# A change to a kernel

A Trainium2 kernel in raw Bass. Each change is traced through the code before it is run; then its result is given, and at the end why.

## The inputs

From the reference program:

~~~python
D_MODEL = 1024
BATCH = 1
SEQ = 256
DEPTH = 2
N_MIXERS = 2
N_RET_LAYERS = (DEPTH + N_MIXERS - 1) // N_MIXERS
N_SB_LAYERS = DEPTH // N_MIXERS
PLE_DIM = 256
D_FF = 2816
FFN_RES_WEIGHT = 0.5
RET_HEADS = 4
RET_DK = D_MODEL // RET_HEADS
RET_QK = RET_HEADS * RET_DK
RET_DV = 2 * RET_DK
RET_V = RET_HEADS * RET_DV
RET_IN = 2 * RET_QK + 2 * RET_V
RET_CHUNK = 128
ROPE_BASE = 10000.0
GN_EPS = 1e-5
SB_HEADS = 8
SB_DH = D_MODEL // SB_HEADS
SB_WIDTH = SB_HEADS * SB_DH
SB_IN = 3 * SB_WIDTH
SB_BLOCK = 128
N_NORMS = 8
RMS_EPS = 1e-6
CONV_WIDTH = D_MODEL
CONV_K = 3
N_HEADS = 16
HEAD_DIM = D_MODEL // N_HEADS
ATTN_WIDTH = N_HEADS * HEAD_DIM
MOBA_BLOCK = 256
MOBA_TOPK = 3
Q_CHUNK = 64
N_CONV_LAYERS = (DEPTH + 1) // 2
N_ATTN_LAYERS = DEPTH // 2
EPS = 1e-6
NEG = -1e30
_drawn_inputs = setup_inputs
def setup_inputs(seed=0):
    out = dict(first_inputs(seed))
    for name, value in second_inputs(seed + 1).items():
        if name != "x":
            out[name + "_2"] = value
    return out
def setup_inputs(seed=0):
    import zlib
    import numpy as np
    out = dict(_drawn_inputs(seed))
    spreads = {}
    factors = {'norm_g_2': 5.584, 'q_norm_g_2': 8.0, 'k_norm_g_2': 8.0}
    for name, (base, spread) in spreads.items():
        noise = np.random.default_rng([zlib.crc32(name.encode()), seed]).standard_normal(out[name].shape)
        drawn = base * np.exp(spread * noise) if base else spread * noise
        out[name] = __import__('jax').numpy.asarray(drawn.astype(out[name].dtype))
    for name, factor in factors.items():
        out[name] = (out[name] * factor).astype(out[name].dtype)
    return out
~~~

## The kernel

This version passes the check below. Parts that the changes do not touch are left out, as marked.

~~~python
from contextlib import ExitStack
import numpy as np
import concourse.bass as bass
from concourse import mybir
F32 = mybir.dt.float32
F32R = mybir.dt.float32r
I32 = mybir.dt.int32
ACT = mybir.ActivationFunctionType
ALU = mybir.AluOpType
AX_X = mybir.AxisListType.X
P = 128
SEQ = 256
NT = SEQ // P
D = 1024
DC = D // P
COLS = 512
# ... lines 17 to 22 stand in the diff
FI = F // FB
FC = F // P
# ... lines 25 to 28 left out
MH, MDH = 16, 64
NEG = -1e30
TWO_PI = 2.0 * np.pi
UPAD = SEQ + 2
# ... lines 33 to 35 left out
RW_QK, RW_QKR, RW_QKT, RW_V, RW_G = 0, 1024, 2048, 3072, 4096
RW_P, RW_Y, RW_GN, RW_DECAY, RW_ROPE = 5120, 5504, 6528, 7040, 7296
# ... lines 38 to 47 stand in the diff
           ("tri", P), ("ones", P), ("dist", 384)]
CONST_AT = {}
# ... lines 50 to 54 left out
def constants():
    c = np.zeros((P, CONST_COLS), np.float32)
    r = np.arange(P)
    def put(name, a):
        lo, hi = CONST_AT[name]
# ... lines 60 to 95 left out
        self.slots = n * per_block if kind == "in" else n
        self.groups = 2 * n if kind == "in" else 4
        self.window = 0 if kind == "in" else (4 if n == 8 else 6)
def make_plan():
    phases, slot, group, used, act, dve = {}, 0, 0, 0, BANKS, BANKS
    release = {}
    for row in phase_list():
        p = Phase(*row)
        p.slot0, p.group0, p.act0, p.dve0 = slot, group, act, dve
# ... lines 105 to 112 left out
        slot += p.slots
        group += p.groups
        act += p.act * p.groups
        dve += p.dve * p.groups
# ... lines 117 to 122 stand in the diff
    return sum(k for _, k in Y_WRITES[:at])
def ret_turned(head, i, y=False):
# ... lines 125 to 139 left out
        at = order.index(q)
# ... lines 141 to 145 left out
def build(nc, x, p_in, positions, norm_gains, ffn_w_gate, ffn_w_up, ffn_w_down, ret_w_in, ret_gn_gain,
          ret_w_out, sb_w_in, sb_w_out, ple_w_gate, ple_w_proj, norm_g_2, conv_w_in_2, conv_w_2,
          conv_w_out_2, attn_w_in_2, q_norm_g_2, k_norm_g_2, attn_w_out_2, consts, out):
    with ExitStack() as ctx:
# ... lines 150 to 157 left out
        x_hi = sb("x_hi", [P, DC, SEQ], F32R)
        x_lo = sb("x_lo", [P, DC, SEQ], F32R)
        y_hi = sb("y_hi", [P, FC, SEQ], F32R)
# ... lines 161 to 163 left out
        post_gain = sb("post_gain", [P, D])
        fg = sb("fg", [P, NT, 2, COLS])
# ... lines 166 to 168 left out
        ident = sb("ident", [P, P])
        gains_a = sb("gains_a", [P, P])
        gains_b = sb("gains_b", [P, 42])
        neg_half = sb("neg_half", [P, 16])
        stat = sb("stat", [P, 136])
        work = sb("work", [P, WORK])
        sums = [ctx.enter_context(nc.psum_tensor(f"sums{i}", [P, COLS], F32)) for i in range(BANKS)]
        turn = [ctx.enter_context(nc.psum_tensor(f"turn{i}", [P, COLS], F32)) for i in range(4)]
# ... lines 177 to 194 left out
        act_read, dve_read = sem("act_read"), sem("dve_read")
# ... lines 196 to 201 left out
        x_hi_made, x_lo_made = sem("x_hi_made"), sem("x_lo_made")
# ... lines 203 to 205 left out
        y_hi_made, y_lo_made = sem("y_hi_made"), sem("y_lo_made")
        p_turned, p_hi_made, p_lo_made = sem("p_turned"), sem("p_hi_made"), sem("p_lo_made")
        gated, gated_sq, fg_made = sem("gated"), sem("gated_sq"), sem("fg_made")
        trig_step, trig_made, angle_made = sem("trig_step"), sem("trig_made"), sem("angle_made")
        out_sent = sem("out_sent")
        mx = {n: sem("mx_" + n) for n in (
            "roped", "rope_step", "turned", "flat", "scores", "weights", "mixed", "stats", "gn_r",
            "gn_step", "gate", "y", "y_step")}
        sbs = {n: sem("sb_" + n) for n in ("turned", "flat", "z", "log", "act_step", "dve_step", "loss", "rem", "a", "o")}
# ... lines 215 to 221 stand in the diff
        pre_gain = {}
        for name, (layer, j) in {"start": (0, 0), "down0": (0, 2), "ret_out": (0, 4), "down1": (0, 6),
                                 "ple_gate0": (1, 0), "down2": (1, 2), "sb_out": (1, 4), "down3": (1, 6)}.items():
            pre_gain[name] = gains_a[:, (layer * 8 + j) * 8:(layer * 8 + j) * 8 + 8]
        pre_gain["ple_gate1"] = gains_b[:, 0:8]
# ... lines 227 to 230 left out
        def lin(value, step, j):
            return value if j is None else j * step + value
        def wait_slot_free(eng, n, j=None):
            if n >= RING:
                kind, value = RELEASE[n - RING]
                if kind == "used":
# ... lines 237 to 242 stand in the diff
                if n >= RAW:
                    sp.wait_ge(lo_made, lin(n - RAW + 1, RING, j))
                for dst, src in parts:
                    sp.dma_start(dst, src).then_inc(raw_loaded[n % RAW], 16)
# ... lines 247 to 286 left out
            def in_weights(name, w, cols, between=None):
                ph = PHASES[name]
                for b, col in enumerate(cols):
                    if b == 2 and between:
                        between()
                    for s in range(ph.per_block):
                        plain(ph.slot0 + b * ph.per_block + s, w, SC * s, col)
# ... lines 294 to 329 left out
            for layer in range(2):
# ... lines 331 to 339 left out
                in_weights(f"ple_proj{layer}", ple_w_proj[layer], [0, COLS])
                out_weights(f"ple_gate{layer}", ple_w_gate[layer], lambda: load_post(f"ple_gate{layer}"))
            in_weights("conv_in", conv_w_in_2[0], [i * D + COLS * half for half in range(2) for i in (1, 2, 0, 3)])
            out_weights("conv_out", conv_w_out_2[0])
            def load_dist():
# ... lines 345 to 351 stand in the diff
                sp.dma_start(out[0, t * P:(t + 1) * P, :], h[:, t, :]).then_inc(out_sent, 16)
            sp.wait_ge(out_sent, 16 * NT)
        @block.tensor
        def _(pe):
            def products(bank, t, n, j, c0, hi, lo, first, last, sign):
                pe.wait_ge(lo_made, lin(n + 1, RING, j))
                rows = slice(t * P, (t + 1) * P)
                for c in range(SC):
# ... lines 360 to 363 left out
                    mm = pe.matmul(bank[:, :], b, wh, start=False, stop=(last and c == SC - 1), skip_group_check=True)
                if sign is not None:
                    mm.then_inc(sign, 1)
            def wait_bank(ph, m, j=None, start=None):
                if j is None:
                    pe.wait_ge(act_read, reads_before(ph, m, True))
                    pe.wait_ge(dve_read, reads_before(ph, m, False))
# ... lines 371 to 381 stand in the diff
                    if hook and s == per - 2:
                        hook()
            def turn_h(b, t):
                for q in range(2):
                    if b == 0:
                        pe.wait_ge(x_loaded, 16 * NT)
                    else:
                        pe.wait_ge(h_new, 4 * (b - 1) + 2 * t + q + 1)
                    for c in range(4):
                        mm = pe.transpose(turn[2 * t + q][:, c * P:(c + 1) * P],
                                          h[:, t, (4 * q + c) * P:(4 * q + c + 1) * P], ident[:, :])
                    mm.then_inc(h_turned, 1)
            def wait_x(b, t):
                pe.wait_ge(x_lo_made, 4 * b + 2 * t + 2)
# ... lines 396 to 404 stand in the diff
                ph = PHASES[name]
                ws = ph.slots - ph.window
# ... lines 407 to 418 left out
                for s in range(ws):
                    for t in range(NT):
                        part(s, t)
                    if s in hooks:
                        hooks[s]()
# ... lines 424 to 432 stand in the diff
                        mm = pe.transpose(turn[0][:, c * SEQ + t * P:c * SEQ + (t + 1) * P],
                                          work[:, 512 + t * FB + c * P:512 + t * FB + (c + 1) * P], ident[:, :])
# ... lines 435 to 444 stand in the diff
                        pe.wait_ge(dve_read, lin(ph.dve0 + 2 * s + 2, 4, j))
                        turn_hidden(s)
                        group(ph, 3 + 2 * s, x_hi, x_lo, j)
                def last_hidden():
                    pe.wait_ge(dve_read, ph.dve0 + 2 * FI)
                    turn_hidden(FI - 1)
                    if f % 2:
                        pe.wait_ge(p_loaded, 32 * (f // 2 + 1))
                        for c in range(2):
                            for t in range(NT):
                                mm = pe.transpose(turn[1][:, c * SEQ + t * P:c * SEQ + (t + 1) * P],
                                                  work[:, 1024 + 256 * t + c * P:1024 + 256 * t + (c + 1) * P], ident[:, :])
                        mm.then_inc(p_turned, 1)
                def rows(count):
                    return lambda: pe.wait_ge(y_lo_made, count)
# ... lines 460 to 468 left out
            def ret_turn_qk(hd):
                pe.wait_ge(mx["roped"], 2 * hd + 2)
                pe.wait_ge(y_lo_made, y_base("ret") + 2 * hd)
                for i in range(2):
                    for c in range(2):
                        for t in range(NT):
                            mm = pe.transpose(turn[i][:, c * SEQ + t * P:c * SEQ + (t + 1) * P],
# ... lines 476 to 478 left out
            def ret_scores(hd):
# ... lines 480 to 484 left out
                for kb in range(2):
                    lo = kb * P
                    for c in range(2):
                        mm = pe.matmul(turn[2][:, kb * SEQ:kb * SEQ + SEQ - lo], k[:, c, lo:lo + P], q[:, c, lo:SEQ],
# ... lines 489 to 498 left out
            def ret_turn_y(hd):
                pe.wait_ge(mx["y"], 2 * hd + 2)
                for i in range(2):
                    for c in range(2):
                        for t in range(NT):
                            mm = pe.transpose(turn[i][:, c * SEQ + t * P:c * SEQ + (t + 1) * P],
# ... lines 505 to 507 left out
            hooks = {}
# ... lines 509 to 530 left out
            def sb_turn(which, half, base):
                pe.wait_ge(act_read, PHASES["sb_in"].act0 + base)
                for i in range(2):
                    for hd in range(2):
                        for t in range(NT):
                            mm = pe.transpose(turn[2 * which + i][:, hd * SEQ + t * P:hd * SEQ + (t + 1) * P],
# ... lines 537 to 539 left out
            def sb_z(hd):
                half, k = hd // 4, hd % 4
                pe.wait_ge(sbs["flat"], 4 * half + 4)
                qT = work[:, SW_QT + k * SEQ:SW_QT + (k + 1) * SEQ]
                kT = work[:, SW_KT + k * SEQ:SW_KT + (k + 1) * SEQ]
# ... lines 545 to 571 left out
            hooks = {
# ... lines 573 to 580 left out
            out_proj("sb_out", 6, y_hi, y_lo,
                     {0: lambda: pe.wait_ge(y_lo_made, yb2 + 4), 4: lambda: pe.wait_ge(y_lo_made, yb2 + 6),
                      6: lambda: pe.wait_ge(y_lo_made, yb2 + 8)},
# ... lines 584 to 586 left out
            def cv_turn(which, half):
                pe.wait_ge(cv["mul"], 4 * half + 2 * which + 2)
                if half:
                    pe.wait_ge(cv["flat"], 2) if which == 0 else pe.wait_ge(cv["y"], 4)
                for i in range(2):
                    for c in range(2):
                        for t in range(NT):
                            at = (CW_C if which == 0 else CW_B) + t * 512 + (2 * i + c) * P
# ... lines 595 to 601 stand in the diff
                      6: lambda: pe.wait_ge(y_lo_made, yb3 + 8)}, {1: lambda: cv_turn(1, 1)})
# ... lines 603 to 608 stand in the diff
                            mm = pe.transpose(turn[2 * which + i][:, c * SEQ + t * P:c * SEQ + (t + 1) * P],
                                              work[:, at + t * 512 + (2 * i + c) * P:at + t * 512 + (2 * i + c + 1) * P],
                                              ident[:, :])
# ... lines 612 to 623 stand in the diff
            def mb_turn_p(hd):
# ... lines 625 to 674 stand in the diff
            pool.wait_ge(const_made, 1)
            step = [0]
            def rsqrt(dst, src, tmp, scale, eps, sign):
                k = src.shape[-1]
                pool.tensor_scalar(tmp, src, scale, eps, ALU.mult, ALU.add).then_inc(pool_step, 1)
                step[0] += 1
                pool.wait_ge(pool_step, step[0])
                pool.tensor_tensor(dst, tmp, neg_half[:, 0:k], ALU.pow).then_inc(sign, 1)
# ... lines 683 to 714 left out
        def _(act):
# ... lines 716 to 726 left out
            def split_to(n):
                while split_next[0] < min(n, SLOTS):
                    split(split_next[0])
                    split_next[0] += 1
            def x_part(b, t):
# ... lines 732 to 735 left out
                act.wait_ge(h_new, 4 * (b - 1) + 2 * t + 2) if b else act.wait_ge(x_loaded, 16 * NT)
                squared(h_squared, 2 * b + t + 1)
                act.activation(junk[:, :], h[:, t, :], ACT.Square, accum_out=h_sq[:, t:t + 1]).then_inc(h_squared, 1)
            def squares(name, t):
                ph = PHASES[name]
                for n in range(2):
                    act.wait_ge(sums_done, ph.group0 + 2 * t + n + 1)
                    squared(act_read, ph.act0 + 2 * t + n + 1)
                    act.activation(junk[:, 0:COLS], sums[(ph.group0 + 2 * t + n) % BANKS][:, :], ACT.Square,
                                   accum_out=f_sq[:, 2 * t + n:2 * t + n + 1]).then_inc(act_read, 1)
            def out_phase(name, b, late, read):
                ph = PHASES[name]
                base, free = ph.slot0, ph.slot0 + ph.slots - ph.window + RING
                split_to(min(base + RING + 1, free))
                for fn in late:
                    fn()
# ... lines 752 to 760 stand in the diff
                act.wait_ge(sums_done, ph.group0 + m + 1)
                kw = dict(scale=r_in[:, m % 2:m % 2 + 1]) if scaled else {}
                act.activation(dst, sums[(ph.group0 + m) % BANKS][:, :], func, **kw).then_inc(act_read, 1)
# ... lines 764 to 767 left out
            def ffn(f, b):
                ph = PHASES[f"ffn_in{f}"]
                def silu(m, j=None):
# ... lines 771 to 774 left out
                    act.activation(work[:, t * FB:(t + 1) * FB], sums[(ph.group0 + m) % BANKS][:, 0:FB], ACT.Silu,
                                   scale=r_in[:, t:t + 1]).then_inc(act_read, 1)
# ... lines 777 to 818 left out
            for hd in range(RH):
                m = 6 * hd
                for t in range(NT):
# ... lines 822 to 825 left out
                    dst = work[:, RW_QK + t * 512:RW_QK + (t + 1) * 512]
# ... lines 827 to 918 left out
            s0 = ph.slot0
# ... lines 920 to 958 left out
            def cv_y_hi(half):
                for c in range(4):
                    act.wait_ge(cv["y"], 4 * half + c + 1)
                    act.activation(y_hi[:, 4 * half + c, :], work[:, CW_Y + c * SEQ:CW_Y + (c + 1) * SEQ],
                                   ACT.Copy).then_inc(y_hi_made, 1)
            for m in range(16):
                half, i, t = m // 8, (m % 8) // 2, m % 2
                if half and t == 0:
# ... lines 967 to 982 stand in the diff
            out_phase("conv_out", 9, [lambda: cv_y_hi(1)], None)
            ph = PHASES["moba_in"]
            b = 9
            start(ph, b)
            for t in range(NT):
                act.wait_ge(r_in_made, 2 * b + t + 1)
# ... lines 989 to 1007 stand in the diff
                    act.activation(sm[:, 0:2], sm[:, 0:2], ACT.Copy, scale=-(MDH ** -0.5)).then_inc(mb["negmax"], 1)
                    act.wait_ge(mb["negmax"], hd + 1)
                    for t in range(NT):
# ... lines 1011 to 1047 stand in the diff
            def split(n, j=None):
                dve.wait_ge(hi_made, lin(n + 1, RING, j))
# ... lines 1050 to 1052 left out
            def split_to(n):
                while split_next[0] < min(n, SLOTS):
                    split(split_next[0])
                    split_next[0] += 1
# ... lines 1057 to 1068 left out
            def gain_rows(name, t):
                ph = PHASES[name]
                dve.wait_ge(post_loaded, 16 * (post_order.index(name) + 1))
                for n in range(2):
                    dve.wait_ge(act_read, ph.act0 + 2 * t + n + 1)
                    dve.tensor_tensor(fg[:, t, n, :], sums[(ph.group0 + 2 * t + n) % BANKS][:, :],
                                      post_gain[:, n * COLS:(n + 1) * COLS], ALU.mult).then_inc(dve_read, 1)
            def add_normed(name, b, t, ready):
                ready()
                dve.wait_ge(r_post_made, 2 * post_order.index(name) + t + 1)
                for q in range(2):
                    dve.scalar_tensor_tensor(out=h[:, t, q * COLS:(q + 1) * COLS], in0=fg[:, t, q, :],
                                             scalar=r_post[:, t:t + 1], in1=h[:, t, q * COLS:(q + 1) * COLS],
                                             op0=ALU.mult, op1=ALU.add).then_inc(h_new, 1)
            def out_phase(name, b, late, first, then):
                ph = PHASES[name]
                base, free = ph.slot0, ph.slot0 + ph.slots - ph.window + RING
                split_to(min(base + RING + 1, free))
                for fn in late:
                    fn()
# ... lines 1089 to 1099 stand in the diff
                out_phase(name, b, late, lambda t: gain_rows(name, t),
                          lambda t: add_normed(name, b, t, lambda: dve.wait_ge(dve_read, ph.dve0 + 2 * t + 2)))
# ... lines 1102 to 1105 left out
            def ffn(f, b):
                ph = PHASES[f"ffn_in{f}"]
                def hidden(m, j=None):
                    t = m % 2
                    dve.wait_ge(act_read, lin(ph.act0 + m + 1, 4, j))
# ... lines 1111 to 1142 left out
            def angles():
                dve.wait_ge(c_loaded, 16 * 4)
                steps = [0]
                def step(ins):
                    steps[0] += 1
                    ins.then_inc(trig_step, 1)
                    dve.wait_ge(trig_step, steps[0])
# ... lines 1150 to 1229 left out
            def y_lo_of(bank, base, k, width=2):
                dve.wait_ge(y_hi_made, base)
                dve.tensor_tensor(y_lo[:, k:k + width, :], bank.rearrange("p (c t) -> p c t", c=width),
                                  y_hi[:, k:k + width, :].bitcast(F32), ALU.subtract).then_inc(y_lo_made, 1)
# ... lines 1234 to 1278 left out
            s0 = ph.slot0
# ... lines 1280 to 1302 left out
            ffn(3, 6)
            ple(1, 7)
# ... lines 1305 to 1346 stand in the diff
                def then(t):
                    for n in range(2):
                        dve.wait_ge(sums_done, ph.group0 + 2 * t + n + 1)
                        cols = slice(n * COLS, (n + 1) * COLS)
# ... lines 1351 to 1357 stand in the diff
            def mb_norm(which, half):
                k = 2 * half + which
                at = (MW_Q, MW_K)[which]
# ... lines 1361 to 1367 stand in the diff
                    mb_steps[0] += 1
                    dve.wait_ge(mb["sq_step"], mb_steps[0])
                    dve.tensor_reduce(qk_sq[:, 8 * t:8 * t + 8], sq.rearrange("p (h d) -> p h d", h=8), AX_X, ALU.add).then_inc(mb["sq"], 1)
                for t in range(NT):
                    rows = work[:, at + t * 512:at + (t + 1) * 512].rearrange("p (h d) -> p h d", h=8)
                    dve.wait_ge(mb["r"], k + 1)
                    dve.tensor_tensor(rows, rows, qk_r[:, 8 * t:8 * t + 8].unsqueeze(2).to_broadcast([P, 8, MDH]),
                                      ALU.mult).then_inc(mb["normed"], 1)
            def mb_finish(hd):
                half = hd // 8
# ... lines 1378 to 1394 stand in the diff
                    dve.wait_ge(mask_loaded, 32)
                    dve.wait_ge(mb["s"], hd + 1)
                    if hd >= 2:
                        dve.wait_ge(mb["pt"], hd - 1)
                    dve.scalar_tensor_tensor(out=work[:, at:at + 384], in0=work[:, MW_DIST:MW_DIST + 384],
                                             scalar=-slope * MDH ** 0.5, in1=turn[hd % 2][:, 0:384],
                                             op0=ALU.mult, op1=ALU.add).then_inc(mb["t"], 1)
# ... lines 1402 to 1434 stand in the diff
INPUTS = ["x", "p", "positions", "norm_gains", "ffn_w_gate", "ffn_w_up", "ffn_w_down", "ret_w_in", "ret_gn_gain",
          "ret_w_out", "sb_w_in", "sb_w_out", "ple_w_gate", "ple_w_proj", "norm_g_2", "conv_w_in_2", "conv_w_2",
          "conv_w_out_2", "attn_w_in_2", "q_norm_g_2", "k_norm_g_2", "attn_w_out_2"]
# ... lines 1438 to 1451 left out
~~~

## The check

Each version is built for the chip and then run in the instruction-level simulator with its race detector on. The run must end, and the outputs must be finite and agree with the reference within bounds. A version can fail by a data race, a semaphore race, a deadlock, NaN or inf, wrong values, a read of memory that it has not written, or a refusal by the build. The simulator fills memory that was never written with NaN and refuses most reads of bytes that still belong to an earlier tile. The race detector takes semaphore waits and drains, with what follows from them, as order. Queue order serves between TensorE's matmuls and transposes, except in the row-tile case below; on another engine it does not order a compute instruction's write after an earlier compute instruction's read, whatever the distance. It also counts as data races, when nothing orders them, two engines on one PSUM bank and 32-partition quadrant, reads included; two matmuls from different row tiles of one tiling mode into one bank and quadrant; and two Pool instructions in which different Q7 cores both read or both write the same 16 partitions, the cores being counted from each operand's start partition. A wait on an engine's compute instruction covers its earlier compute instructions. Most reads of SBUF or PSUM bytes last written under another tensor's name are refused, padding included.

## Change 1, to the kernel above

~~~diff
--- before.py
+++ after.py
@@ -17,6 +17,7 @@
 SC = 2
 RING = 8
 RAW = 4
+TURN_AHEAD = 2
 BANKS = 4
 F = 2816
 FB = 256
@@ -38,10 +39,9 @@
 SW_QK, SW_V, SW_QT, SW_KT, SW_HEAD = 0, 1024, 2048, 3072, 4096
 SW_MASK, SW_NEG, SW_TRI, SW_ONES = 7168, 7552, 7936, 8064
 CW_C, CW_X, CW_B, CW_Z, CW_U = 0, 1024, 2048, 3072, 4096
-CW_TMP = CW_U + 4 * UPAD
-CW_Y = CW_TMP + 512
-MW_Q, MW_V, MW_Z, MW_QT, MW_KT, MW_HEAD = 0, 1024, 2048, 3072, 4096, 5120
-MW_DIST, MW_K, MW_SQ = 6700, 7084, 8108
+CW_Y = CW_U + 4 * UPAD
+MW_Q, MW_K, MW_V, MW_Z, MW_QT, MW_KT = 0, 1024, 2048, 3072, 4096, 5120
+MW_HEAD, MW_DIST, MW_SQ = 6144, 7680, 8064
 AW_FREQ, AW_POS, AW_ANGLE, AW_K, AW_KH = 1536, 1664, 1792, 2048, 2304
 WORK = 8700
 _WIDTHS = [("ident", P), ("inv_freq", P), ("decay", RH * SEQ), ("sb_mask", 384), ("sb_neg", 384),
@@ -117,6 +117,7 @@
         phases[p.name] = p
     return phases, release, slot
 PHASES, RELEASE, SLOTS = make_plan()
+MOBA_BLOCKS = [(0, 0), (1, 0), (0, 1), (1, 1), (2, 0), (2, 1), (3, 0), (3, 1)]
 Y_WRITES = [("ffn0", FI), ("ret", 2 * RH), ("ffn1", FI), ("ffn2", FI), ("sb", SH), ("ffn3", FI), ("conv", DC), ("moba", 4)]
 def y_base(name):
     at = [n for n, _ in Y_WRITES].index(name)
@@ -215,7 +216,7 @@
         cv = {n: sem("cv_" + n) for n in ("mul", "turned", "flat", "step", "y", "pad")}
         mb = {n: sem("mb_" + n) for n in (
             "sq", "sq_step", "r", "normed", "turned", "flat", "s", "t", "max", "negmax", "exp",
-            "pt", "pt_flat", "o", "recip", "y", "y_turned")}
+            "pt", "pt_flat", "o", "recip", "rows", "gated", "y_turned")}
         block = ctx.enter_context(nc.Block())
         boundaries = ["start", "down0", "ret_out", "down1", "ple_gate0", "down2", "sb_out", "down3",
                       "ple_gate1", "conv_out"]
@@ -237,6 +238,16 @@
                     eng.wait_ge(slot_used, lin(value, 6, j))
                 else:
                     eng.wait_ge(sums_done, lin(value, 4, j))
+        def mb_transposed(half):
+            if half == 0:
+                return work[:, MW_QT:MW_QT + 1024], work[:, MW_KT:MW_KT + 1024]
+            rows = fg[:, :, :, :].rearrange("p t q n -> p (t q n)")
+            return rows[:, 0:1024], rows[:, 1024:2048]
+        def mb_values(half):
+            rows = post_gain[:, :] if half else work[:, MW_V:MW_V + 1024]
+            return rows.rearrange("p (t n) -> p t n", t=2)
+        def mb_y_bank(half, i):
+            return turn[0] if (half, i) == (1, 1) else turn[3]
         @block.sync
         def _(sp):
             def load_slot(n, parts, j=None):
@@ -345,7 +356,7 @@
                 sp.wait_ge(cv["y"], DC)
                 sp.dma_start(work[:, MW_DIST:MW_DIST + 384],
                              consts[:, CONST_AT["dist"][0]:CONST_AT["dist"][1]]).then_inc(mask_loaded, 16)
-            in_weights("moba_in", attn_w_in_2[0], [i * D + COLS * half for half in range(2) for i in range(4)], load_dist)
+            in_weights("moba_in", attn_w_in_2[0], [i * D + COLS * half for i, half in MOBA_BLOCKS], load_dist)
             out_weights("moba_out", attn_w_out_2[0])
             for t in range(NT):
                 sp.wait_ge(h_new, 4 * len(boundaries) - 4 + 2 * t + 2)
@@ -371,11 +382,13 @@
                 else:
                     pe.wait_ge(act_read, lin(ph.act0 + ph.act * (m - 3), 4 * ph.act, j))
                     pe.wait_ge(dve_read, lin(ph.dve0 + ph.dve * (m - 3), 4 * ph.dve, j))
-            def group(ph, m, hi, lo, j=None, hook=None):
+            def group(ph, m, hi, lo, j=None, hook=None, new_x=None):
                 wait_bank(ph, m, j)
                 t, per = m % 2, ph.per_block
                 for s in range(per):
                     n = ph.slot0 + (m // 2) * per + s
+                    if new_x is not None:
+                        pe.wait_ge(x_lo_made, 4 * new_x + 2 * t + (2 * s) // per + 1)
                     last = s == per - 1
                     sign = sums_done if last else (slot_used if t == 1 else None)
                     products(sums[(ph.group0 + m) % BANKS], t, n, j, SC * s, hi, lo, s == 0, last, sign)
@@ -396,9 +409,8 @@
             def in_proj(name, b, hooks):
                 ph = PHASES[name]
                 for m in range(ph.groups):
-                    if m < 2:
-                        wait_x(b, m)
-                    group(ph, m, x_hi, x_lo, hook=(lambda: turn_h(b, 1)) if m == 0 else None)
+                    group(ph, m, x_hi, x_lo, hook=(lambda: turn_h(b, 1)) if m == 0 else None,
+                          new_x=b if m < 2 else None)
                     if m in hooks:
                         hooks[m]()
             def out_proj(name, b, hi, lo, waits, hooks):
@@ -424,9 +436,9 @@
                 for s in range(ws, ph.slots):
                     part(s, 0)
                 for s in range(ws, ph.slots):
+                    if s == ph.slots - TURN_AHEAD and b is not None:
+                        turn_h(b, 0)
                     part(s, 1)
-                    if s == ph.slots - 2 and b is not None:
-                        turn_h(b, 0)
             def turn_hidden(i):
                 for c in range(2):
                     for t in range(NT):
@@ -435,10 +447,8 @@
                 mm.then_inc(hid_turned, 1)
             def ffn(f, b):
                 ph = PHASES[f"ffn_in{f}"]
-                wait_x(b, 0)
-                group(ph, 0, x_hi, x_lo, hook=lambda: turn_h(b, 1))
-                wait_x(b, 1)
-                group(ph, 1, x_hi, x_lo)
+                group(ph, 0, x_hi, x_lo, hook=lambda: turn_h(b, 1), new_x=b)
+                group(ph, 1, x_hi, x_lo, new_x=b)
                 with pe.Fori(0, (FI - 1) // 2) as j:
                     for s in range(2):
                         group(ph, 2 + 2 * s, x_hi, x_lo, j)
@@ -595,7 +605,7 @@
                             mm = pe.transpose(turn[2 * which + i][:, c * SEQ + t * P:c * SEQ + (t + 1) * P],
                                               work[:, at:at + P], ident[:, :])
                     mm.then_inc(cv["turned"], 1)
-            in_proj("conv_in", 8, {4: lambda: cv_turn(0, 0), 8: lambda: cv_turn(1, 0), 12: lambda: cv_turn(0, 1)})
+            in_proj("conv_in", 8, {5: lambda: cv_turn(0, 0), 9: lambda: cv_turn(1, 0), 13: lambda: cv_turn(0, 1)})
             yb3 = y_base("conv")
             out_proj("conv_out", 9, y_hi, y_lo,
                      {0: lambda: pe.wait_ge(y_lo_made, yb3 + 4), 4: lambda: pe.wait_ge(y_lo_made, yb3 + 6),
@@ -603,6 +613,8 @@
             def mb_turn(which, half):
                 at = (MW_Q, MW_K)[which]
                 pe.wait_ge(mb["normed"], 4 * half + 2 * which + 2)
+                if half:
+                    pe.wait_ge(mb["flat"], 2 * which + 2)
                 for i in range(2):
                     for c in range(2):
                         for t in range(NT):
@@ -612,12 +624,13 @@
                     mm.then_inc(mb["turned"], 1)
             def mb_scores(hd):
                 half, k = hd // 8, hd % 8
-                pe.wait_ge(mb["flat"], 4 * half + 4)
-                if k >= 2:
+                pe.wait_ge(mb["flat"], 8 if half else 6)
+                if hd >= 2:
                     pe.wait_ge(mb["t"], hd - 1)
                 c, r = k // 2, slice((k % 2) * MDH, (k % 2 + 1) * MDH)
-                qT = work[r, MW_QT + c * SEQ:MW_QT + (c + 1) * SEQ]
-                kT = work[r, MW_KT + c * SEQ:MW_KT + (c + 1) * SEQ]
+                q, k_t = mb_transposed(half)
+                qT = q[r, c * SEQ:(c + 1) * SEQ]
+                kT = k_t[r, c * SEQ:(c + 1) * SEQ]
                 b = turn[hd % 2]
                 pe.matmul(b[:, 0:P], qT[:, 0:P], kT[:, 0:P], start=True, stop=True, skip_group_check=True)
                 pe.matmul(b[:, P:384], qT[:, P:SEQ], kT[:, 0:SEQ], start=False, stop=True, skip_group_check=True).then_inc(mb["s"], 1)
@@ -625,50 +638,56 @@
                 pe.wait_ge(mb["exp"], 2 * hd + 2)
                 if hd:
                     pe.wait_ge(mb["pt_flat"], hd)
+                else:
+                    pe.wait_ge(mb["flat"], 8)
                 at = MW_HEAD + (hd % 2) * 768
                 for c in range(3):
                     mm = pe.transpose(turn[2][:, c * P:(c + 1) * P], work[:, at + c * P:at + (c + 1) * P], ident[:, :])
                 mm.then_inc(mb["pt"], 1)
             def mb_mix(hd):
+                half = hd // 8
                 pe.wait_ge(mb["pt_flat"], hd + 1)
-                if hd % 8:
-                    pe.wait_ge(mb["y"], 2 * hd)
+                pe.wait_ge(act_read, PHASES["moba_in"].act0 + 10 + 2 * half)
                 at = MW_HEAD + (hd % 2) * 768 + 384
-                v = work[:, MW_V:MW_V + 1024].rearrange("p (t n) -> p t n", t=2)
+                v = mb_values(half)
                 cols = slice((hd % 8) * MDH, (hd % 8 + 1) * MDH)
-                b = turn[3]
+                b = turn[hd % 2][:, 384:512]
                 pe.matmul(b[:, 0:MDH], work[:, at:at + P], v[:, 0, cols], start=True, stop=True, skip_group_check=True)
                 pe.matmul(b[:, MDH:2 * MDH], work[:, at + P:at + 2 * P], v[:, 0, cols], start=False, stop=False, skip_group_check=True)
                 pe.matmul(b[:, MDH:2 * MDH], work[:, at + 2 * P:at + 3 * P], v[:, 1, cols], start=False, stop=True,
                           skip_group_check=True).then_inc(mb["o"], 1)
-            def mb_stage(half, k):
+            def mb_stage(k):
                 for i, fn in ((0, mb_scores), (2, mb_mix), (1, mb_turn_p)):
-                    if 0 <= k - i < 4:
+                    if 0 <= k - i < MH // 2:
                         for hd in range(2):
-                            fn(8 * half + 2 * (k - i) + hd)
-            def mb_turn_y(half):
-                pe.wait_ge(mb["y"], 16 * half + 16)
-                for i in range(2):
-                    for c in range(2):
-                        for t in range(NT):
-                            mm = pe.transpose(turn[i][:, c * SEQ + t * P:c * SEQ + (t + 1) * P],
-                                              work[:, MW_Z + t * 512 + (2 * i + c) * P:MW_Z + t * 512 + (2 * i + c + 1) * P],
-                                              ident[:, :])
-                    mm.then_inc(mb["y_turned"], 1)
+                            if fn is mb_mix and k - i >= MH // 2 - 2:
+                                pe.wait_ge(mb["t"], MH)
+                                pe.wait_ge(mb["rows"], 2 * (2 * (k - i) + hd) - 2)
+                            fn(2 * (k - i) + hd)
+            def mb_turn_y(half, i):
+                pe.wait_ge(mb["gated"], 2 * half + 2)
+                bank = mb_y_bank(half, i)
+                if (half, i) == (0, 0):
+                    pe.wait_ge(mb["flat"], 8)
+                elif (half, i) != (1, 1):
+                    pe.wait_ge(y_lo_made, y_base("moba") + 2 * half + i)
+                at = (MW_Q, MW_K)[half]
+                for c in range(2):
+                    for t in range(NT):
+                        mm = pe.transpose(bank[:, c * SEQ + t * P:c * SEQ + (t + 1) * P],
+                                          work[:, at + t * 512 + (2 * i + c) * P:at + t * 512 + (2 * i + c + 1) * P],
+                                          ident[:, :])
+                mm.then_inc(mb["y_turned"], 1)
             yb4 = y_base("moba")
-            hooks = {2: lambda: mb_turn(0, 0), 4: lambda: mb_turn(1, 0), 12: lambda: mb_turn_after(0), 13: lambda: mb_turn_after(1)}
-            hooks.update({5 + k: lambda k=k: mb_stage(0, k) for k in range(6)})
-            hooks[11] = lambda: mb_turn_y(0)
-            hooks.update({14 + k: lambda k=k: mb_stage(1, k) for k in range(2)})
-            def mb_turn_after(which):
-                pe.wait_ge(y_lo_made, yb4 + 2)
-                mb_turn(which, 1)
+            hooks = {3: lambda: mb_turn(0, 0), 5: lambda: mb_turn(1, 0), 7: lambda: mb_turn(0, 1),
+                     8: lambda: (mb_turn(1, 1), mb_stage(0)),
+                     14: lambda: (mb_stage(6), mb_turn_y(0, 0)), 15: lambda: (mb_stage(7), mb_turn_y(0, 1))}
+            hooks.update({8 + k: lambda k=k: mb_stage(k) for k in range(1, 6)})
             in_proj("moba_in", 9, hooks)
-            out_hooks = {k: lambda k=k: mb_stage(1, k + 2) for k in range(3)}
-            out_hooks[3] = lambda: (mb_stage(1, 5), mb_turn_y(1))
             out_proj("moba_out", None, y_hi, y_lo,
-                     {0: lambda: pe.wait_ge(y_lo_made, yb4 + 2), 4: lambda: pe.wait_ge(y_lo_made, yb4 + 3),
-                      6: lambda: pe.wait_ge(y_lo_made, yb4 + 4)}, out_hooks)
+                     {0: lambda: pe.wait_ge(y_lo_made, yb4 + 1), 2: lambda: pe.wait_ge(y_lo_made, yb4 + 2),
+                      4: lambda: pe.wait_ge(y_lo_made, yb4 + 3), 6: lambda: pe.wait_ge(y_lo_made, yb4 + 4)},
+                     {0: lambda: mb_stage(8), 1: lambda: mb_stage(9), 3: lambda: (mb_turn_y(1, 0), mb_turn_y(1, 1))})
         @block.gpsimd
         def _(pool):
             pool.memset(neg_half[:, :], -0.5).then_inc(const_made, 1)
@@ -752,9 +771,9 @@
                 split_to(free)
                 if read:
                     read(0)
+                split_to(base + ph.slots + 4)
                 if b is not None:
                     x_part(b, 0)
-                split_to(base + ph.slots + 4)
                 if read:
                     read(1)
             def copy_rows(ph, m, dst, func=ACT.Copy, sign=None, scaled=True):
@@ -967,16 +986,16 @@
                     act.wait_ge(cv["turned"], 2 if i < 2 else 4)
                 at = (CW_C, CW_X, CW_B, CW_Z)[i] + t * 512
                 copy_rows(ph, m, work[:, at:at + 512], ACT.Silu if i == 3 else ACT.Copy)
-                if m in (4, 12):
+                if m in (5, 13):
                     for k in range(2):
                         act.wait_ge(cv["turned"], 4 * half + k + 1)
                         if half:
-                            act.wait_ge(cv["y"], 4)
+                            act.wait_ge(cv["step"], 12)
                         else:
                             act.wait_ge(cv["pad"], 1)
                         act.activation(work[:, CW_U:CW_U + 4 * UPAD].rearrange("p (c t) -> p c t", c=4)[:, 2 * k:2 * k + 2, 2:UPAD],
                                        turn[k][:, :].rearrange("p (c t) -> p c t", c=2), ACT.Copy).then_inc(cv["flat"], 1)
-                if m == 9:
+                if m == 10:
                     cv_y_hi(0)
                 if m % 2 == 1:
                     split_to(min(ph.slot0 + 4 * (m // 2) + 12, ph.slot0 + 36))
@@ -989,19 +1008,16 @@
             def mb_flat(which, half):
                 for i in range(2):
                     act.wait_ge(mb["turned"], 4 * half + 2 * which + i + 1)
-                    if half:
-                        act.wait_ge(mb["s"], 8)
-                    at = (MW_QT if which == 0 else MW_KT) + 512 * i
-                    act.activation(work[:, at:at + 512], turn[2 * which + i][:, :], ACT.Copy,
+                    act.activation(mb_transposed(half)[which][:, 512 * i:512 * (i + 1)], turn[2 * which + i][:, :], ACT.Copy,
                                    scale=gains_b[:, 40 + which:41 + which]).then_inc(mb["flat"], 1)
-            def mb_stage(half, k):
-                for hd in range(8 * half + 2 * k - 2, 8 * half + 2 * k) if 1 <= k < 5 else ():
+            def mb_stage(k):
+                for hd in range(2 * k - 2, 2 * k) if 1 <= k < MH // 2 + 1 else ():
                     at = MW_HEAD + (hd % 2) * 768
                     act.wait_ge(mb["pt"], hd + 1)
                     if hd >= 2:
                         act.wait_ge(mb["o"], hd - 1)
                     act.activation(work[:, at + 384:at + 768], turn[2][:, 0:384], ACT.Copy).then_inc(mb["pt_flat"], 1)
-                for hd in range(8 * half + 2 * k, 8 * half + 2 * k + 2) if k < 4 else ():
+                for hd in range(2 * k, 2 * k + 2) if k < MH // 2 else ():
                     sm = soft[:, 6 * (hd % 8):6 * (hd % 8) + 6]
                     at = MW_HEAD + (hd % 2) * 768
                     act.wait_ge(mb["max"], 2 * hd + 2)
@@ -1011,37 +1027,39 @@
                         cols = slice(at, at + P) if t == 0 else slice(at + P, at + 384)
                         act.activation(work[:, cols], work[:, cols], ACT.Exp, scale=MDH ** -0.5, bias=sm[:, t:t + 1],
                                        accum_out=sm[:, 2 + t:3 + t]).then_inc(mb["exp"], 1)
-            def mb_y_hi(half):
-                for i in range(2):
-                    act.wait_ge(mb["y_turned"], 2 * half + i + 1)
-                    act.activation(y_hi[:, 4 * half + 2 * i:4 * half + 2 * i + 2, :],
-                                   turn[i][:, :].rearrange("p (c t) -> p c t", c=2), ACT.Copy).then_inc(y_hi_made, 1)
+            def mb_y_hi(half, i):
+                act.wait_ge(mb["y_turned"], 2 * half + i + 1)
+                act.activation(y_hi[:, 4 * half + 2 * i:4 * half + 2 * i + 2, :],
+                               mb_y_bank(half, i)[:, :].rearrange("p (c t) -> p c t", c=2), ACT.Copy).then_inc(y_hi_made, 1)
             for m in range(16):
-                half, i, t = m // 8, (m % 8) // 2, m % 2
-                if i < 2 and half:
-                    act.wait_ge(mb["turned"], 2 * i + 2)
-                if i == 2 and half:
-                    act.wait_ge(mb["o"], 8)
-                if i == 3 and half:
-                    act.wait_ge(mb["y_turned"], 2)
-                at = (MW_Q, MW_K, MW_V, MW_Z)[i] + t * 512
-                copy_rows(ph, m, work[:, at:at + 512], ACT.Silu if i == 3 else ACT.Copy)
-                if m in (2, 4):
-                    mb_flat(m // 2 - 1, 0)
-                if m % 2 == 1:
-                    split_to(min(ph.slot0 + 4 * (m // 2) + 12, ph.slot0 + 36))
-                if 5 <= m < 11:
-                    mb_stage(0, m - 5)
-                if m == 11:
-                    mb_y_hi(0)
-                if m in (12, 13):
-                    mb_flat(m - 12, 1)
+                (i, half), t = MOBA_BLOCKS[m // 2], m % 2
+                if i < 2:
+                    if half:
+                        act.wait_ge(mb["turned"], 2 * i + 2)
+                    dst = work[:, (MW_Q, MW_K)[i] + t * 512:(MW_Q, MW_K)[i] + (t + 1) * 512]
+                elif i == 2:
+                    dst = mb_values(half)[:, t, :]
+                else:
+                    if half:
+                        act.wait_ge(mb["gated"], t + 1)
+                    dst = work[:, MW_Z + t * 512:MW_Z + (t + 1) * 512]
+                copy_rows(ph, m, dst, ACT.Silu if i == 3 else ACT.Copy)
+                if m in (1, 3, 5):
+                    split_to(ph.slot0 + 2 * m + 10)
+                if m in (3, 5, 7, 8):
+                    mb_flat(*{3: (0, 0), 5: (1, 0), 7: (0, 1), 8: (1, 1)}[m])
+                if m == 7:
+                    split_to(ph.slot0 + 22)
+                if m >= 8:
+                    mb_stage(m - 8)
+                    split_to(ph.slot0 + 24 + 2 * (m - 8))
                 if m >= 14:
-                    mb_stage(1, m - 14)
-            split_to(PHASES["moba_out"].slot0 + 8)
-            for k in range(2, 6):
-                mb_stage(1, k)
-            mb_y_hi(1)
+                    mb_y_hi(0, m - 14)
+            split_to(SLOTS)
+            mb_stage(8)
+            mb_stage(9)
+            mb_y_hi(1, 0)
+            mb_y_hi(1, 1)
         @block.vector
         def _(dve):
             split_next = [0]
@@ -1089,11 +1107,11 @@
                 split_to(free)
                 first(0)
                 then(0)
+                split_to(base + ph.slots + 4)
                 if b is not None:
                     x_part(b, 0)
-                split_to(base + ph.slots + 4)
                 first(1)
-                split_to(base + ph.slots + 6)
+                split_to(base + ph.slots + 5)
                 then(1)
             def plain_post(name, b, late):
                 ph = PHASES[name]
@@ -1305,42 +1323,45 @@
             ph = PHASES["conv_in"]
             dve.memset(work[:, CW_U:CW_U + 4 * UPAD].rearrange("p (c t) -> p c t", c=4)[:, :, 0:2], 0.0).then_inc(cv["pad"], 1)
             start(ph, 8)
-            conv_steps = [0]
             def cv_mul(half, which, t):
                 a, b = ((CW_C, CW_X), (CW_B, CW_Z))[which]
                 dve.wait_ge(act_read, ph.act0 + 8 * half + 4 * which + 2 + t + 1)
                 dve.tensor_tensor(work[:, a + t * 512:a + (t + 1) * 512], work[:, a + t * 512:a + (t + 1) * 512],
                                   work[:, b + t * 512:b + (t + 1) * 512], ALU.mult).then_inc(cv["mul"], 1)
             def cv_conv(half):
+                for k in range(3):
+                    for c in range(4):
+                        u = work[:, CW_U + c * UPAD + k:CW_U + c * UPAD + k + SEQ]
+                        y = work[:, CW_Y + c * SEQ:CW_Y + (c + 1) * SEQ]
+                        tap = gains_b[:, 16 + 8 * k + 4 * half + c:17 + 8 * k + 4 * half + c]
+                        if k == 0:
+                            dve.wait_ge(cv["flat"], 2 * half + c // 2 + 1)
+                            if half:
+                                dve.wait_ge(y_lo_made, y_base("conv") + 4)
+                            dve.tensor_scalar(y, u, tap, None, ALU.mult).then_inc(cv["step"], 1)
+                        else:
+                            dve.wait_ge(cv["step"], 12 * half + 4 * (k - 1) + c + 1)
+                            dve.scalar_tensor_tensor(out=y, in0=u, scalar=tap, in1=y, op0=ALU.mult,
+                                                     op1=ALU.add).then_inc(cv["step"], 1)
+            def cv_gate(half):
                 for c in range(4):
-                    u = work[:, CW_U + c * UPAD:CW_U + (c + 1) * UPAD]
-                    tmp = [work[:, CW_TMP + k * SEQ:CW_TMP + (k + 1) * SEQ] for k in range(2)]
-                    tap = [gains_b[:, 16 + 8 * k + 4 * half + c:17 + 8 * k + 4 * half + c] for k in range(3)]
-                    def step(ins):
-                        conv_steps[0] += 1
-                        ins.then_inc(cv["step"], 1)
-                        dve.wait_ge(cv["step"], conv_steps[0])
-                    dve.wait_ge(cv["flat"], 2 * half + c // 2 + 1)
-                    if half or c:
-                        dve.wait_ge(cv["y"], 4 * half + c)
-                    step(dve.tensor_scalar(tmp[0], u[:, 0:SEQ], tap[0], None, ALU.mult))
-                    for k in (1, 2):
-                        step(dve.scalar_tensor_tensor(out=tmp[k % 2], in0=u[:, k:k + SEQ], scalar=tap[k], in1=tmp[(k + 1) % 2],
-                                                      op0=ALU.mult, op1=ALU.add))
+                    y = work[:, CW_Y + c * SEQ:CW_Y + (c + 1) * SEQ]
+                    dve.wait_ge(cv["step"], 12 * half + 8 + c + 1)
                     dve.wait_ge(cv["turned"], 4 * half + 2 + c // 2 + 1)
-                    dve.tensor_tensor(work[:, CW_Y + c * SEQ:CW_Y + (c + 1) * SEQ], tmp[0],
-                                      turn[2 + c // 2][:, (c % 2) * SEQ:(c % 2 + 1) * SEQ], ALU.mult).then_inc(cv["y"], 1)
+                    dve.tensor_tensor(y, y, turn[2 + c // 2][:, (c % 2) * SEQ:(c % 2 + 1) * SEQ], ALU.mult).then_inc(cv["y"], 1)
                 for c in range(4):
                     y_lo_of(work[:, CW_Y + c * SEQ:CW_Y + (c + 1) * SEQ], y_base("conv") + 4 * half + c + 1, 4 * half + c, 1)
-            split_to(ph.slot0 + 16)
+            split_to(ph.slot0 + 14)
             cv_mul(0, 0, 0); cv_mul(0, 0, 1)
             split_to(ph.slot0 + 20)
+            cv_conv(0)
             cv_mul(0, 1, 0); cv_mul(0, 1, 1)
             split_to(ph.slot0 + 24)
-            cv_conv(0)
-            split_to(ph.slot0 + 28)
+            cv_gate(0)
+            split_to(ph.slot0 + 30)
             cv_mul(1, 0, 0); cv_mul(1, 0, 1)
             split_to(ph.slot0 + 36)
+            cv_conv(1)
             cv_mul(1, 1, 0); cv_mul(1, 1, 1)
             def add_sums(name):
                 ph = PHASES[name]
@@ -1351,7 +1372,7 @@
                         dve.tensor_tensor(h[:, t, cols], sums[(ph.group0 + 2 * t + n) % BANKS][:, :], h[:, t, cols],
                                           ALU.add).then_inc(h_new, 1)
                 return then
-            out_phase("conv_out", 9, [lambda: cv_conv(1)], lambda t: None, add_sums("conv_out"))
+            out_phase("conv_out", 9, [lambda: cv_gate(1)], lambda t: None, add_sums("conv_out"))
             ph = PHASES["moba_in"]
             start(ph, 9)
             mb_steps = [0]
@@ -1361,7 +1382,7 @@
                 for t in range(NT):
                     rows = work[:, at + t * 512:at + (t + 1) * 512]
                     sq = work[:, MW_SQ:MW_SQ + 512]
-                    dve.wait_ge(act_read, ph.act0 + 8 * half + 2 * which + t + 1)
+                    dve.wait_ge(act_read, ph.act0 + 4 * half + 2 * which + t + 1)
                     if 2 * k + t:
                         dve.wait_ge(mb["sq"], 2 * k + t)
                     dve.tensor_tensor(sq, rows, rows, ALU.mult).then_inc(mb["sq_step"], 1)
@@ -1378,17 +1399,23 @@
                 sm = soft[:, 6 * (hd % 8):6 * (hd % 8) + 6]
                 dve.wait_ge(mb["exp"], 2 * hd + 2)
                 dve.reciprocal(sm[:, 4:6], sm[:, 2:4]).then_inc(mb["recip"], 1)
+                dve.wait_ge(mb["turned"], 6 + 2 * half)
                 dve.wait_ge(mb["recip"], hd + 1)
                 dve.wait_ge(mb["o"], hd + 1)
                 for t in range(NT):
-                    dve.wait_ge(act_read, ph.act0 + 8 * half + 6 + t + 1)
-                    z = work[:, MW_Z + t * 512 + (hd % 8) * MDH:MW_Z + t * 512 + (hd % 8 + 1) * MDH]
-                    dve.scalar_tensor_tensor(out=z, in0=turn[3][:, t * MDH:(t + 1) * MDH], scalar=sm[:, 4 + t:5 + t],
-                                             in1=z, op0=ALU.mult, op1=ALU.mult).then_inc(mb["y"], 1)
-            def mb_stage(half, k):
-                for hd in range(8 * half + 2 * k - 4, 8 * half + 2 * k - 2) if 2 <= k < 6 else ():
+                    at = (MW_Q, MW_K)[half] + t * 512 + (hd % 8) * MDH
+                    dve.tensor_scalar(work[:, at:at + MDH], turn[hd % 2][:, 384 + t * MDH:384 + (t + 1) * MDH],
+                                      sm[:, 4 + t:5 + t], None, ALU.mult).then_inc(mb["rows"], 1)
+            def mb_gate(half):
+                dve.wait_ge(mb["rows"], 16 * half + 16)
+                for t in range(NT):
+                    y = work[:, (MW_Q, MW_K)[half] + t * 512:(MW_Q, MW_K)[half] + (t + 1) * 512]
+                    dve.wait_ge(act_read, ph.act0 + 12 + 2 * half + t + 1)
+                    dve.tensor_tensor(y, y, work[:, MW_Z + t * 512:MW_Z + (t + 1) * 512], ALU.mult).then_inc(mb["gated"], 1)
+            def mb_stage(k):
+                for hd in range(2 * k - 4, 2 * k - 2) if k >= 2 else ():
                     mb_finish(hd)
-                for hd in range(8 * half + 2 * k, 8 * half + 2 * k + 2) if k < 4 else ():
+                for hd in range(2 * k, 2 * k + 2) if k < MH // 2 else ():
                     sm = soft[:, 6 * (hd % 8):6 * (hd % 8) + 6]
                     at = MW_HEAD + (hd % 2) * 768
                     slope = float(np.float32(2.0 ** (-8.0 * (hd + 1) / MH)))
@@ -1402,33 +1429,30 @@
                     dve.wait_ge(mb["t"], hd + 1)
                     dve.tensor_reduce(sm[:, 0:1], work[:, at:at + P], AX_X, ALU.max).then_inc(mb["max"], 1)
                     dve.tensor_reduce(sm[:, 1:2], work[:, at + P:at + 384], AX_X, ALU.max).then_inc(mb["max"], 1)
-            def mb_y_lo(half):
-                for i in range(2):
-                    y_lo_of(turn[i][:, :], y_base("moba") + 2 * half + i + 1, 4 * half + 2 * i)
+            def mb_y_lo(half, i):
+                y_lo_of(mb_y_bank(half, i)[:, :], y_base("moba") + 2 * half + i + 1, 4 * half + 2 * i)
             s0 = ph.slot0
             split_to(s0 + 12)
             mb_norm(0, 0)
             split_to(s0 + 16)
             mb_norm(1, 0)
             split_to(s0 + 20)
-            mb_stage(0, 0)
-            mb_stage(0, 1)
-            split_to(s0 + 24)
-            mb_stage(0, 2)
-            mb_stage(0, 3)
-            split_to(s0 + 28)
-            mb_stage(0, 4)
-            mb_stage(0, 5)
             mb_norm(0, 1)
-            mb_y_lo(0)
             mb_norm(1, 1)
-            split_to(s0 + 36)
-            mb_stage(1, 0)
-            mb_stage(1, 1)
-            split_to(PHASES["moba_out"].slot0 + 8)
-            for k in range(2, 6):
-                mb_stage(1, k)
-            mb_y_lo(1)
+            split_to(s0 + 22)
+            for k in range(8):
+                mb_stage(k)
+                if k == 5:
+                    mb_gate(0)
+                split_to(s0 + 24 + 2 * k)
+                if k >= 6:
+                    mb_y_lo(0, k - 6)
+            split_to(SLOTS)
+            mb_stage(8)
+            mb_stage(9)
+            mb_gate(1)
+            mb_y_lo(1, 0)
+            mb_y_lo(1, 1)
             then = add_sums("moba_out")
             then(0)
             then(1)
~~~

### Trace

1. Hunks in order.
- `TURN_AHEAD = 2`. `CW_TMP` goes and `CW_Y` = 5128. New MW offsets in `work`.
- `MOBA_BLOCKS` order: q0, k0, q1, k1, v0, v1, z0, z1. `mb["y"]` is replaced by `rows` and `gated`.
- Half 1 qT/kT go to `fg`, half 1 v to `post_gain`; y banks are `turn[3]` and `turn[0]`.
- PE: `new_x` waits on `x_lo_made`; `turn_h(b, 0)` moves earlier; conv hooks at 5, 9, 13; `mb_mix` writes `turn[hd % 2][:, 384:512]`; stages 0 to 9 run over all 16 heads.
- ACT: `split_to` moves before `x_part`; conv at m = 5, 13, 10; new moba loop.
- DVE: the same `out_phase` move; `cv_conv`/`cv_gate` in place; `mb_finish` writes `MW_Q`/`MW_K`; `mb_gate` is new.

2. Layout. HEAD 6144+1536 = 7680; DIST 7680..8064; SQ 8064..8576 < 8700. `CW_Y` spans 5128..6152, clear of DIST. `MW_KT` and HEAD overlap `CW_Y`, but they are written after conv_out, whose PE waits reach `y_lo_made` yb3+8. `fg` holds 2048 floats and `post_gain` 1024, which the slices fit exactly. Both are SBUF fp32, written by ACT under their own names before PE reads them. Their printed readers, `gain_rows` and `add_normed`, precede the `h_new` counts that `turn_h(8, ·)` waits on.

3. `new_x`. With four slots per block (8 chunks, SC = 2), s = 0,1 wait 4b+2t+1 and read chunks 0..3; s = 2,3 wait +2 and read chunks 4..7. This matches `turn_h`, where q = 0 turns chunks 0..3. The `x_part` lines that increment `x_lo_made` are left out.

4. `out_phase` move: can `split_to(base + slots + 4)` block `x_part`? With window 4, free = slots+4, so the call does nothing. With window 6 it needs slot slots−5, released in `part(s, 1)`, which precedes `turn_h` at s = slots−2. `turn_h(b, 0)` needs `h_new` from `then(0)`, which DVE issues before the split. No cycle forms.

5. Conv counts. `step` runs 1..4 (k=0), 5..8, 9..12. k=1 waits c+1, k=2 waits 4+c+1, `cv_gate` waits 8+c+1: each in-place update follows its own predecessor. The ACT rewrite of U at m=13 waits `step` 12, all reads of half 0. The half 1 write of Y waits `y_lo_made` base+4; those `y_lo_of` calls waited on `y_hi_made`, so both readers are covered.

6. Conv progress. A split to N needs slot N−9 released and `lo_made` ≥ N−4 for the raw load.
- DVE split 20 needs ACT m=5, which needs hook 5: groups 4,5 (slots 8..11) and `mul` 2, both earlier.
- `cv_gate(0)` needs hook 9 (slots 16..19) and y_hi at m=10 (slots 20..23); DVE stands at 24.
- ACT split 28 at m=9 needs `lo_made` 24, which is met.
- DVE split 30 needs ACT m=11, group 11, available. Split 36 needs m=13, `mul` 6, done before it.

7. Moba turns. `turned` counts (0,0) 1,2; (1,0) 3,4; (0,1) 5,6; (1,1) 7,8, and `flat` counts the same way. `mb_turn(0,1)` waits `flat` 2 and `(1,1)` waits 4, freeing their banks. `mb_scores(0)` writes `turn[0]` after `flat` 6, the last read of `turn[0]`/`turn[1]`. `mb_turn_p(0)` and `mb_turn_y(0,0)` wait `flat` 8 for `turn[2]` and `turn[3]`. `mb_norm` waits act0+4·half+2·which+t+1: (0,1) gives 5,6, which are m = 4,5, block q1. ACT overwrites Q at m=4 after `turned` 2 and K at m=6 after `turned` 4.

8. Shared bank: do scores, mix and the DVE reads meet on `turn[hd % 2]`? The Trainium skill, page "PSUM — Partial Sum Buffer", counts disjoint columns of one bank as a collision. PE stage k runs scores(2k, 2k+1), then mix(2k−4, 2k−3). DVE stage k runs finish(2k−4, 2k−3), then t(2k, 2k+1).
- k=2: scores(4) waits `t` 3 and scores(5) waits `t` 4, so t(2) and t(3) are done before mix(0) and mix(1).
- finish(0) waits `o` 1, which covers scores 4,5. t(4) follows finish(1), which waited `o` 2.
- k=3: scores(6) waits `t` 5, that is t(4), which covers finish(0) and finish(1). mix(2) then overwrites columns already read.
- k=8: no scores; mix(12) waits `t` 16 and `rows` 22 = finish(10); mix(13) waits 24.
- k=9: waits 26 = finish(12) and 28 = finish(13).
Every pair has a wait between it.

9. Written-bits. By the same page, `start=True` clears bits, not data. mix's first matmul clears the bank while the finished scores remain readable. Columns 448:512 are overwritten, then accumulated. The next scores clear the bank again before writing 128:384. Heads sharing a bank share parity and hence the 64-row tile; mix uses all 128 rows.

10. Rows and gate. finish waits `turned` 6 (Q) or 8 (K) before it overwrites them. mix waits act0+10 (v0, m=8,9) or +12 (v1). `mb_gate(0)` at k=5 has `rows` 16 from finish(7) and act0+13,14, which is z0. ACT writes z1 after `gated` t+1. `soft` reuse by head 8 follows DVE waits on `exp` and `t`. `mb_turn_y(0,1)` waits base+1 and `(1,0)` waits base+2, freeing `turn[3]`. `(1,1)` takes `turn[0]` after `gated` 4, hence after `rows` 32. The product o·recip·z is unchanged.

11. Moba progress.
- m=7: `mb_flat(0,1)` needs `normed` 6, after DVE split 20, which ACT made at m=5.
- m=8: group 8 has slots 16..19; `normed` 8 needs act0+8.
- Split 24+2k needs slot 15+2k: 15 (group 7), 17 and 19 (group 9), up to 29 (group 15), each released before the hook of that stage.
- Group 10 needs 24 (after stage 0), group 12 needs 28 (stage 2), group 14 needs 32 (stage 4).
- ACT m=14 waits `gated` 1, which depends only on m ≤ 13.
- `split_to(SLOTS)` needs slot 31, group 15.
- In moba_out, hooks 0 and 1 give `o` 16, hook 3 turns half 1, and the waits +1..+4 at s = 0,2,4,6 match chunk pairs.

12. Weighing. No race, cycle or stale read appears in the printed lines. The riskiest new access is `mb_mix` into the score bank, closed by `pe.wait_ge(mb["t"], hd - 1)` and, in the tail, by the `t`/`rows` waits in `mb_stage`. The remaining doubt lies in the unprinted `x_part`, `start` and `part`. The forecast is a pass.

Verdict before the run: it passes the check (chance of passing: 80 in 100).

### Result

The version passed the check.

## Why change 1 passed

A near version failed with a data race:

~~~text
PsumBankConflict: PSUM bank conflict (core 0): PE WRITE(turn0) and the earlier DVE READ(turn0) both use PSUM bank 4, partitions 0-31, and nothing orders them: the earlier instruction is DVE instruction #1036 and engine PE is only synchronized with DVE instructions through #1032.
[cut]
~~~

From that version to this one:

~~~diff
--- before.py
+++ after.py
@@ -662,4 +662,5 @@
                         for hd in range(2):
                             if fn is mb_mix and k - i >= MH // 2 - 2:
+                                pe.wait_ge(mb["t"], MH)
                                 pe.wait_ge(mb["rows"], 2 * (2 * (k - i) + hd) - 2)
                             fn(2 * (k - i) + hd)
~~~

The fragile place is `mb_mix` writing `turn[hd % 2][:, 384:512]`, the bank from which DVE reads scores at `[:, 0:384]`. The rule stands in the message and in the Trainium skill, page "PSUM — Partial Sum Buffer": two engines on one bank and quadrant conflict when nothing orders them, even on disjoint columns.

In stages 2 to 7, `mb_scores` precedes the mixes and waits `mb["t"]` at `hd - 1`, which puts all earlier DVE reads of both banks ahead of them. Stage 8 has no scores, so that wait is absent. `mb_mix(12)` writes `turn[0]`, and DVE's stage 7 runs finish(10), finish(11), then the score reads of heads 14 and 15. The `rows` wait for head 12 is 2·12−2 = 22, which reaches only finish(10). The line `pe.wait_ge(mb["t"], MH)` demands 16 and so covers the reads of heads 14 and 15.

The near version lacked that line and reported "PE WRITE(turn0) and the earlier DVE READ(turn0)". PE was synchronized through #1032 while the read was #1036. The message does not name the pair, but the gap of four fits `mb_mix(12)` against head 14's `scalar_tensor_tensor` on `turn[0][:, 0:384]`: after finish(10), finish(11) issues one `reciprocal` and two `tensor_scalar`, and that read is the fourth instruction. The same skill page gives a collision error and wrong reads for such an overlap on the chip (not run).

The trace in hindsight. Step 8 decided it, naming "mix(12) waits `t` 16", the line whose absence raced in the near version.



Steps 2, 3, 4, 6 and 11 rested on left-out lines: `x_part`, `start`, `part`, `split`, the release table and `per_block`. The pass settles those doubts for the simulator only.

To carry over. When a second PE output is moved into spare columns of a PSUM bank that another engine reads, run the drain stages of the software pipeline by hand. A wait supplied by a stage that drops out at the tail must be replaced by one that covers the last read of that bank, unless a wait that stays already covers it.
